# A change to a kernel

A Trainium2 kernel in raw Bass. Each change is traced through the code before it is run; then its result is given, and at the end why.

## The inputs

From the reference program:

~~~python
D_MODEL = 1024
BATCH = 1
SEQ = 256
DEPTH = 1
HEAD_DIM = 64
RWKV_HEADS = 12
RWKV_WIDTH = RWKV_HEADS * HEAD_DIM
DECAY_LORA = 64
ICLR_LORA = 64
GATE_LORA = 128
ATTN_GROUPS = ((128, 1), (512, 4), (2048, 16))
HEADS_PER_GROUP = 4
ATTN_HEADS = HEADS_PER_GROUP * len(ATTN_GROUPS)
ATTN_WIDTH = ATTN_HEADS * HEAD_DIM
ATTN_OUT_WIDTH = HEADS_PER_GROUP * HEAD_DIM
ATTN_BLOCK = 128
ROPE_THETA = 10000.0
D_FF = -(-8 * D_MODEL // (3 * 256)) * 256
SHIFT_WIDTH = 3 * RWKV_WIDTH + DECAY_LORA + ICLR_LORA + GATE_LORA
IN_WIDTH = SHIFT_WIDTH + 3 * ATTN_WIDTH + 2 * D_MODEL
NORM_EPS = 1e-6
GN_EPS = 64e-5
DEPTH_2 = 2
HEAD_DIM_2 = D_MODEL // 16
NSA_HEADS = 8
NSA_KV_GROUPS = 2
FOX_HEADS = 4
MOBA_HEADS = 4
MIX_WIDTH = (NSA_HEADS + FOX_HEADS + MOBA_HEADS) * HEAD_DIM_2
ROPE_DIM = HEAD_DIM_2 // 4
ROPE_THETA_2 = 500000.0
CMP_LEN = 32
CMP_STRIDE = 16
CMP_HIDDEN = 4 * HEAD_DIM_2
SLC_LEN = 64
SLC_TOPN = 8
WIN = 512
MOBA_BLOCK = 256
MOBA_TOPK = 3
QBLOCK = 128
def setup_inputs(seed=0):
    out = dict(first_inputs(seed))
    for name, value in second_inputs(seed + 1).items():
        if name != "x":
            out[name + "_2"] = value
    return out
def setup_inputs(seed=0):
    import zlib
    import numpy as np
    out = dict(_drawn_inputs(seed))
    spreads = {}
    factors = {'g_post_mix': 3.297,
     'w2': 8.0,
     'k_k': 3.583,
     'k_a': 2.856,
     'lnx_w': 4.956,
     'lnx_b': 8.0,
     'g_pre_ffn': 2.757,
     'g_post_ffn': 4.017,
     'norm_g_2': 3.259,
     'b_ada_2': 5.547,
     'fox_fbias_2': 64.0,
     'cmp_pos_2': 6.478}
    for name, (base, spread) in spreads.items():
        noise = np.random.default_rng([zlib.crc32(name.encode()), seed]).standard_normal(out[name].shape)
        drawn = base * np.exp(spread * noise) if base else spread * noise
        out[name] = __import__('jax').numpy.asarray(drawn.astype(out[name].dtype))
    for name, factor in factors.items():
        out[name] = (out[name] * factor).astype(out[name].dtype)
    return out
~~~

## The kernel

This version passes the check below. Parts that the changes do not touch are left out, as marked.

~~~python
import math
from contextlib import ExitStack
import numpy as np
import concourse.bass as bass
from concourse import mybir
F32 = mybir.dt.float32
I32 = mybir.dt.int32
ACT = mybir.ActivationFunctionType
ALU = mybir.AluOpType
AX = mybir.AxisListType
P = 128
D = 1024
S = 256
NT = S // P
KD = D // P
FF = 2816
FC = FF // 256
LAYERS = 2
HD = 64
SCALE = HD ** -0.5
RW = 768
PAIRS = RW // P
# ... lines 23 to 26 left out
SLOT = 4096
SHIFT_TILES = 20
# ... lines 29 to 35 left out
)
# ... lines 37 to 43 stand in the diff
LAYER_WIDTHS = (("b_ada", 72), ("norm_g", 3 * KD), ("fox_bias", 4), ("cmp_pos", 32), ("cmp_w2", 2 * 2 * HD))
# ... lines 45 to 50 left out
CONST_AT, CONST_N = columns(CONST_WIDTHS)
EARLY_AT, EARLY_N = columns(EARLY_WIDTHS)
PARAM_AT, PARAM_N = columns(PARAM_WIDTHS)
# ... lines 54 to 57 left out
    a, early = np.zeros((P, CONST_N), np.float32), np.zeros((P, EARLY_N - 2 * RW), np.float32)
# ... lines 59 to 65 left out
    row, col = i[:, None], i[None, :]
# ... lines 67 to 100 left out
    ang = (np.arange(S, dtype=np.float32)[None, :] * inv[i % half][:, None]).astype(np.float32)
# ... lines 102 to 111 left out
def cols(v):
    return np.asarray(v).reshape(-1, P).T
def k_tiles(w):
    kdim, n = w.shape
# ... lines 116 to 125 stand in the diff
        cols(g["lnx_w"][0]), cols(g["lnx_b"][0]),
    ], axis=1)
    assert params.shape == (P, PARAM_N)
    layers = np.stack([np.concatenate([
# ... lines 130 to 132 left out
    const, early = constants()
# ... lines 134 to 142 left out
        chunks = [
            np.concatenate([part(512, 640), part(640, 768), part(768, 896), part(1024, 1152)], 1),
            nq,
            part(1304, 1816),
            part(2076, 2588),
            np.concatenate([part(896, 1024), part(1152, 1280), part(1816, 2072)], 1),
            np.concatenate([part(2588, 2844), part(1280, 1304), part(2072, 2076)], 1),
        ]
        in2.append(np.concatenate([k_tiles(c) for c in chunks], 1))
# ... lines 152 to 155 left out
    up = [w.reshape(D, 2, FC, 256).transpose(2, 0, 1, 3).reshape(FC, KD, P, 512).transpose(0, 2, 1, 3).reshape(FC, P, SLOT) for w in up]
    down = [w.reshape(FC, 2, P, D).transpose(0, 2, 1, 3).reshape(FC, P, 2 * D) for w in down]
    return {
# ... lines 159 to 166 stand in the diff
        "in2": np.stack(in2),
        "cmp1": np.stack([k_tiles(g["cmp_w1_2"][l, i]) for l in range(LAYERS) for i in range(2)]),
# ... lines 169 to 179 stand in the diff
        self.engine, self.sem, self.base, self.n = engine, sem, 0, 0
# ... lines 181 to 183 left out
    def settle(self):
        self.engine.wait_ge(self.sem, self.base + self.n)
# ... lines 186 to 190 left out
def wait(engine, sem, value):
    if isinstance(value, int) and value <= 0:
        return
    engine.wait_ge(sem, value)
def build(nc, T, out, upto=99, probe=None):
    LAYERS_RUN = LAYERS if upto >= 9 else 0
    with ExitStack() as ctx:
        def sb(name, shape, dt=F32):
            return ctx.enter_context(nc.sbuf_tensor(name, shape, dt))
        def sem(name):
            return ctx.enter_context(nc.semaphore(name))
        const = sb("const", [P, CONST_N])
        params = sb("params", [P, PARAM_N])
        x = sb("x_res", [P, NT, D])
        xn = sb("xn", [P, NT, D])
        hT = sb("hT", [P, KD, S])
        ring = sb("ring", [P, 2, SLOT])
        ring_down = sb("ring_down", [P, 2, 2 * D])
        scratch = sb("scratch", [P, 3072])
        act_t = scratch[:, 0:1024].rearrange("p (b k n) -> p b k n", b=2, k=2)
# ... lines 211 to 219 stand in the diff
        cos2 = sb("cos2", [P, S])
        sin2 = sb("sin2", [P, S])
# ... lines 222 to 231 stand in the diff
        early = ring_down[:].rearrange("p b n -> p (b n)")
        lora = early[:, 0:2 * RW]
# ... lines 234 to 239 left out
        def PR(name, a=0, b=None):
            at, w = PARAM_AT[name]
            return params[:, at + a:at + (w if b is None else b)]
        def NOW(name, a=0, b=None):
            at, w = LAYER_AT[name]
            return now[:, at + a:at + (w if b is None else b)]
        def places(start, *widths):
            out = []
            for w in widths:
                out.append(arena[:, start:start + w])
                start += w
            assert start <= ARENA, start
            return out
# ... lines 253 to 270 left out
        sig, merged = arena[:, Z2:Z2 + 4096], arena[:, Z2 + 4096:Z2 + 6144]
# ... lines 272 to 278 left out
        kbuf = scratch[:, 1544:2056].rearrange("p (w n) -> p w n", w=2)
# ... lines 280 to 285 stand in the diff
        zb = zb.rearrange("p (i j g c) -> p i j g c", i=2, j=16, g=2)
# ... lines 287 to 290 left out
        pb = pb.rearrange("p (b n) -> p b n", b=4)
# ... lines 292 to 301 stand in the diff
        cm_evac = sem("cm_evac")
# ... lines 303 to 306 left out
        tm_full = sem("tm_full")
# ... lines 308 to 315 stand in the diff
        xn_ready = sem("xn_ready")
        ht_full = sem("ht_full")
        ht_act = sem("ht_act")
        ht_dve = sem("ht_dve")
        row_full = sem("row_full")
        row_ready = sem("row_ready")
        silu_ready = sem("silu_ready")
        act_ready = sem("act_ready")
        out_full = sem("out_full")
# ... lines 325 to 332 left out
        dve_step = sem("dve_step")
# ... lines 334 to 336 left out
        ang_ready = sem("ang_ready")
        trig_ready = sem("trig_ready")
        now_ready = sem("now_ready")
        ym_full = sem("ym_full")
# ... lines 341 to 391 left out
        pass_done = sem("pass_done")
# ... lines 393 to 395 left out
        gn_var = sem("gn_var")
# ... lines 397 to 435 left out
        def full_count(g, more=0):
            return 16 * (g // 2 + 1) + 8 * more
# ... lines 438 to 446 left out
        T1, Q1, R1 = tiles(["shift"] * SHIFT_TILES + ["rope1"] * 12,
                           [shifted[:, j * S:(j + 1) * S] for j in range(SHIFT_TILES)] + [qk1[:, j * S:(j + 1) * S] for j in range(12)])
        TG, _, _ = tiles(["sigmoid"] * 16, [sig[:, j * S:(j + 1) * S] for j in range(16)])
        T2, Q2, R2 = tiles(["rope2", "copy", "rope2", "rope2"] + ["rope2"] * 4 + ["copy"] * 4 + ["rope2"] * 4,
                           [cm2[:, j * S:(j + 1) * S] for j in range(16)])
        CM_G, CM_2 = len(T1), len(T1) + len(TG)
# ... lines 453 to 474 left out
        def _(sp):
            sp.dma_start(params[:], T["params"]).then_inc(s_params, 16)
            released = [None, None]
            def load(g, src, release):
                if released[0]:
                    wait(sp, *released[0])
# ... lines 481 to 548 stand in the diff
                    for c in range(2):
                        load(g + 4 + c, T["cmp1"][2 * l + c], (cmp_full, 2 * l + c + 1))
# ... lines 551 to 558 left out
            else:
                sp.wait_ge(y_ready, NT)
                sp.dma_start(out, xn[:]).then_inc(s_out, 16)
                sp.wait_ge(s_out, 16)
        @block.tensor
        def _(pe):
            mm = pe.matmul
# ... lines 566 to 584 stand in the diff
                    for k in range(2):
                        for t in range(NT):
                            last = pe.transpose(bank[4 + b][:, k * S + t * P:k * S + t * P + P],
# ... lines 588 to 593 stand in the diff
                              start=True, stop=True)
                last.then_inc(row_full, 1)
# ... lines 596 to 598 left out
            def ffn(g, f, n, more=0):
                def up(c, i=0):
                    w = chunk(g + c, more + i)
                    if c >= 2:
                        pe.wait_ge(act_ready, FC * f + c + i - 1)
# ... lines 604 to 632 left out
            def channel_major(g, table, base, rbase, more=0):
                def rotate(j):
                    kind, q, r, _ = table[j]
                    if r is None:
                        return
                    pe.wait_ge(cm_evac, base + j + 1)
                    wait(pe, rope_used, since(rbase, r - 1))
                    mm(bank[6 + r % 2][:, 0:S], K(kind), raw[:, q % 3, 1:S + 1], start=True, stop=True).then_inc(rope_full, 1)
                for j in range(len(table)):
                    if j % 4 == 0:
                        w = chunk(g + j // 4, more)
                    wait(pe, cm_evac, since(base, j - 1))
                    n = j % 4
                    for k in range(KD):
                        last = mm(bank[4 + j % 2][:, 0:S], w[:, k * 512 + n * P:k * 512 + n * P + P], hT[:, k, :],
                                  start=(k == 0), stop=(k == KD - 1))
                    last.then_inc(cm_full, 1)
                    if j:
                        rotate(j - 1)
                rotate(len(table) - 1)
# ... lines 653 to 659 left out
            def project(g, lhs, more=0):
                for h in range(2):
                    w = chunk(g + h, more)
                    for t in range(NT):
                        for k in range(KD):
                            last = mm(bank[2 * t + h], lhs(k, t), w[:, k * 512:(k + 1) * 512], start=(k == 0), stop=(k == KD - 1))
                    last.then_inc(out_full, 1)
# ... lines 667 to 696 left out
            def rwkv():
# ... lines 698 to 807 left out
                pe.wait_ge(pass_done, PAIRS // 2)
# ... lines 809 to 812 left out
                for n in range(3):
# ... lines 814 to 824 stand in the diff
# ... lines 825 to 830 left out
                    last.then_inc(ym_full, 1)
# ... lines 832 to 838 stand in the diff
                pe.wait_ge(row_ready, n + 1)
# ... lines 840 to 925 left out
# ... lines 926 to 941 stand in the diff
                attention1()
            if upto >= 4:
# ... lines 944 to 978 stand in the diff
                    else:
                        act.wait_ge(x_ready, 4 * n - 2 * (1 - t))
# ... lines 981 to 996 stand in the diff
                    if q is not None:
                        wait(act, cm_out, since(qbase, q - 2))
                        dest = raw[:, q % 3, 1:S + 1]
                    f(dest, bank[4 + j % 2][:, 0:S], ACT.Sigmoid if kind == "sigmoid" else ACT.Copy).then_inc(cm_evac, 1)
            def ffn(fn):
                def one(c, i=0):
                    act.wait_ge(up_full, FC * fn + c + i + 1)
                    wait(act, act_ready, FC * fn + c + i - 1 if c >= 2 else FC * fn)
                    f(silu[:, c % 2], bank[4 + 2 * (c % 2)], ACT.Silu).then_inc(silu_ready, 1)
                one(0)
                one(1)
                with act.Fori(0, FC - 3, 2) as i:
                    one(2, i)
                    one(3, i)
                one(FC - 1)
# ... lines 1012 to 1067 left out
            def mixer2(l):
# ... lines 1069 to 1085 left out
                f(cpt, bank[0][:, 0:S], ACT.Copy).then_inc(cpt_ready, 1)
                for i in range(NU + 4):
                    if i < NU:
                        act.wait_ge(s_max, U + i + 1)
                        c = 2 * (i % 4)
                        for q, (a, b) in enumerate(((0, P), (P, 384))):
                            last = f(pb[:, i % 4, a:b], pb[:, i % 4, a:b], ACT.Exp, bias=nb[:, c + q:c + q + 1], scale=SCALE,
                                     accum_out=rs[:, c + q:c + q + 1])
                        last.then_inc(p_raw, 1)
                    for pair, u in LAST_OF_PAIR.items():
# ... lines 1096 to 1108 stand in the diff
            if upto >= 2:
                for i in range(4):
                    act.wait_ge(tm_full, i + 1)
# ... lines 1112 to 1134 stand in the diff
                act.drain().then_inc(probe_go, 1)
        @block.vector
        def _(dve):
            v = Steps(dve, dve_step)
            tt, ts, stt = dve.tensor_tensor, dve.tensor_scalar, dve.scalar_tensor_tensor
            mod3 = mod[:].rearrange("p (s j k) -> p s j k", s=3, j=3)
            def angles():
                turn_hi = 6.28125
# ... lines 1143 to 1150 stand in the diff
                v.settle()
                for dst, quarter in ((sin2, 0.0), (cos2, 0.25)):
# ... lines 1153 to 1163 left out
                    v.settle()
                    last = ts(dst[:], posf, math.pi, -math.pi, ALU.min, ALU.max)
# ... lines 1166 to 1172 stand in the diff
                v(dve.reciprocal(stat[:, 6:8], stat[:, 4:6]))
                v.settle()
                for t in range(NT):
# ... lines 1176 to 1181 stand in the diff
                        last = ts(hT[:, k], bank[4 + b][:, (k % 2) * S:(k % 2 + 1) * S], mod_scale[:, sub, k:k + 1],
                                  mod[:, 24 * sub + k:24 * sub + k + 1], ALU.mult, ALU.add)
                last.then_inc(ht_dve, 1)
            def finish(n, source, value, rms):
                dve.wait_ge(source, value)
                dve.wait_ge(row_ready, n + 1)
# ... lines 1188 to 1196 left out
                for j in range(4):
                    wait(dve, x_ready, 4 * n + j - 1)
# ... lines 1199 to 1204 left out
            def channel_major(table, base, qbase, rbase):
                for j, (kind, q, r, dest) in enumerate(table):
                    if kind == "shift":
                        dve.wait_ge(cm_pre, q + 1)
# ... lines 1209 to 1225 stand in the diff
                    one(2, i)
                    one(3, i)
                one(FC - 1)
            def masked_max(dst, scores, mask, out):
                return dve.tensor_tensor_reduce(out=dst, in0=scores, in1=mask, scale=1.0, scalar=-3e38, op0=ALU.add, op1=ALU.max, accum_out=out)
            def attention1():
                def maxima(i):
                    dve.wait_ge(s1_full, i + 1)
                    wait(dve, s1_t, 3 * (i - 1))
# ... lines 1235 to 1239 left out
                    v.settle()
# ... lines 1241 to 1250 stand in the diff
                    wait(dve, s1_pv, i)
# ... lines 1252 to 1254 left out
            def rwkv():
# ... lines 1256 to 1265 left out
                for ps in range(PAIRS // 2):
# ... lines 1267 to 1272 left out
                    for lp in range(2):
# ... lines 1274 to 1288 left out
                        for h in range(2):
# ... lines 1290 to 1300 left out
                            tt(inv_x[:, 2 * m2:2 * m2 + 2], inv_x[:, 2 * m2:2 * m2 + 2], ident.unsqueeze(1).broadcast_to([P, 2, P]), ALU.add).then_inc(sc_ready, 1)
                    for j in range(len(LEVELS)):
                        for lp in range(2):
# ... lines 1304 to 1306 left out
                            if j == 0:
                                dve.wait_ge(y0_ready, 2 * (2 * ps + lp) + 2)
# ... lines 1309 to 1314 stand in the diff
                    dve.wait_ge(zt_full, ps + 1)
# ... lines 1316 to 1352 left out
            def merge():
                dve.wait_ge(cm_evac, CM_G + 16)
                for n in range(16):
                    dve.wait_ge(ym_full, n + 1)
                    if n < 8:
                        tt(merged[:, n * S:(n + 1) * S], bank[4 + n % 2][:, 0:S], sig[:, (8 + n) * S:(9 + n) * S], ALU.mult).then_inc(ym_read, 1)
                    else:
# ... lines 1360 to 1378 stand in the diff
                dve.tensor_copy(mod_gate[:, 1], mod3[:, 1, 2]).then_inc(mod_ready, 1)
            def mixer2(l):
                base, qbase, rbase, U = CM_2 + 16 * l, Q1 + Q2 * l, R1 + R2 * l, NU * l
                channel_major(T2, base, qbase, rbase)
                dve.wait_ge(swap_full, l + 1)
# ... lines 1384 to 1453 left out
                for i in range(NU + 2):
# ... lines 1455 to 1475 left out
                    if i >= 2:
                        u = i - 2
# ... lines 1478 to 1495 stand in the diff
                rwkv()
            if upto >= 5:
                merge()
# ... lines 1499 to 1511 stand in the diff
                    mixer2(l)
                    finish(3 + 3 * l, out_full, 4 + 2 * l, False)
# ... lines 1514 to 1518 left out
                dve.wait_ge(row_ready, 9)
                dve.wait_ge(xn_ready, 18)
                for t in range(NT):
                    tt(xn[:, t], xn[:, t], row[:], ALU.mult).then_inc(y_ready, 1)
# ... lines 1523 to 1525 left out
        def _(pool):
            g = Steps(pool, pool_step)
            tt, ts = pool.tensor_tensor, pool.tensor_scalar
            def channel_major(table, base, qbase):
                for j, (kind, q, _, _) in enumerate(table):
                    if q is None:
                        continue
                    pool.wait_ge(cm_evac, base + j + 1)
                    wait(pool, cm_out, since(qbase, q - 2))
# ... lines 1535 to 1541 stand in the diff
# ... lines 1542 to 1627 left out
def program(nc, arrays, upto=99, probe=None):
    T = {n: nc.dram_tensor(f"in_{n}", a.shape, mybir.dt.from_np(a.dtype), kind="ExternalInput").ap() for n, a in arrays.items()}
# ... lines 1630 to 1639 left out
~~~

## The check

Each version is built for the chip and then run in the instruction-level simulator with its race detector on. The run must end, and the outputs must be finite and agree with the reference within bounds. A version can fail by a data race, a semaphore race, a deadlock, NaN or inf, wrong values, a read of memory that it has not written, or a refusal by the build. The simulator fills memory that was never written with NaN and refuses most reads of bytes that still belong to an earlier tile.

## Change 1, to the kernel above

~~~diff
--- before.py
+++ after.py
@@ -37,7 +37,7 @@
 EARLY_WIDTHS = (("lora", 2 * RW), ("dilated", 3 * 384), ("score_mask", 512),
                 ("level1", P), ("level1_t", P), ("levels_t", len(LEVELS) * P))
 PARAM_WIDTHS = (
-    ("c", 2 * KD), ("b_ada1", 48), ("g_norm", 2 * KD), ("g_post", 2 * KD),
+    ("b_ada1", 48), ("g_norm", 2 * KD), ("g_post", 2 * KD),
     ("final_g", KD), ("mu", SHIFT_TILES), ("w0", 6), ("a0", 6), ("k_k", 6),
     ("k_a", 6), ("r_k", 6), ("lnx_w", 6), ("lnx_b", 6),
 )
@@ -116,10 +116,13 @@
     return np.ascontiguousarray(np.asarray(w).reshape(kdim // P, P, n).transpose(1, 0, 2).reshape(P, -1))
 def chunked(w, width=512):
     return np.stack([k_tiles(w[:, j:j + width]) for j in range(0, w.shape[1], width)])
+def rows_chunked(w):
+    k, n = w.shape
+    return np.ascontiguousarray(w.T.reshape(n // 512, 4, P, k).transpose(0, 2, 1, 3).reshape(n // 512, P, 4 * k))
 def layout(inp):
     g = {k: np.asarray(v) for k, v in inp.items()}
     params = np.concatenate([
-        cols(g["c"][0]), cols(g["c_2"][0]), cols(g["b_ada"][0]),
+        cols(g["b_ada"][0]),
         cols(g["g_pre_mix"][0]), cols(g["g_pre_ffn"][0]), cols(g["g_post_mix"][0]), cols(g["g_post_ffn"][0]),
         cols(g["final_g_2"]), cols(g["mu_shift"][0]), cols(g["w0"][0]),
         cols(g["a0"][0]), cols(g["k_k"][0]), cols(g["k_a"][0]), cols(g["r_k"][0].reshape(-1)),
@@ -159,8 +162,8 @@
         "const": const, "params": params, "layers": layers,
         "early": np.concatenate([np.concatenate([g["w2"][0], g["a2"][0]], 0), g["g2"][0], early], 1),
         "x": g["x"][0].reshape(NT, P, D).transpose(1, 0, 2).reshape(P, NT * D),
-        "pos": g["positions_2"],
-        "ada": np.concatenate([chunked(g["w_ada"][0])] + [chunked(g["w_ada_2"][l]) for l in range(LAYERS)]),
+        "pos": g["positions_2"], "c": g["c"], "c_2": g["c_2"],
+        "ada": np.concatenate([rows_chunked(g["w_ada"][0])] + [rows_chunked(g["w_ada_2"][l]) for l in range(LAYERS)]),
         "in1": chunked(first), "in1_v": k_tiles(v[:, 512:]), "gates1": chunked(np.concatenate([ga, gb], 1)),
         "w_a": chunked(g["w_a"][0]), "w_b": k_tiles(g["w_b"][0]), "w_out": chunked(g["w_out"][0]),
         "up": np.concatenate(up), "down": np.concatenate(down),
@@ -169,11 +172,14 @@
         "w_out2": np.concatenate([chunked(w_out2[l]) for l in range(LAYERS)]),
     }
 ADA1_CHUNKS, ADA2_CHUNKS = 12, 18
-G_MIX1 = ADA1_CHUNKS
-G_FFN1 = G_MIX1 + 19
+FIRST = 4
+G_MIX1 = FIRST
+G_ADA = G_MIX1 + 10
+G_GATES = G_ADA + ADA2_CHUNKS
+G_FFN1 = G_GATES + 9
 G_LAYER = G_FFN1 + FC
 MIX2_CHUNKS = 10
-PER_LAYER = ADA2_CHUNKS + 2 * FC + MIX2_CHUNKS
+PER_LAYER = 2 * FC + MIX2_CHUNKS
 assert G_LAYER % 2 == 0 and PER_LAYER % 2 == 0
 class Steps:
     def __init__(self, engine, sem):
@@ -211,9 +217,8 @@
         silu = scratch[:, 1024:2048].rearrange("p (b n) -> p b n", b=2)
         fin = scratch[:, 2048:3072].rearrange("p (t n) -> p t n", t=2)
         row = sb("row", [P, D])
-        silu_c = sb("silu_c", [P, 2 * KD])
         mod = sb("mod", [P, 72])
-        mod_raw = sb("mod_raw", [P, 72])
+        mod_raw = sb("mod_raw", [P, 3, 72])
         mod_scale = sb("mod_scale", [P, 3, KD])
         mod_gate = sb("mod_gate", [P, 3, KD])
         stat = sb("stat", [P, 48])
@@ -222,10 +227,9 @@
         raw = sb("raw", [P, 3, S + 2])
         pre = sb("pre", [P, 3, S])
         rot = sb("rot", [P, 2, S])
-        pos_i = hT[:, 7].bitcast(I32)
         now = sb("layer_now", [P, LAYER_N])
         mx, nb, rs, ri = (sb(n, [P, 24]) for n in ("mx", "neg_max", "row_sum", "row_scale"))
-        ARENA = 24200
+        ARENA = 24064
         arena = sb("arena", [P, ARENA])
         psum = ctx.enter_context(nc.psum_tensor("psum", [P, 8, 512], F32))
         bank = [psum[:, b, :] for b in range(8)]
@@ -280,6 +284,11 @@
         bbuf = scratch[:, 2056:2568].rearrange("p (w n) -> p w n", w=2)
         state = pre[:].rearrange("p a n -> p (a n)").rearrange("p (w c n) -> p w c n", w=2, c=3)
         trans = rot[:].rearrange("p a n -> p (a n)").rearrange("p (w c n) -> p w c n", w=2, c=2)
+        ada_tile = arena[:, 18304:22400].rearrange("p (b n) -> p b n", b=4)
+        c_row = arena[:, 22400:23424]
+        ada_slot = arena[:, 0:4 * SLOT].rearrange("p (b n) -> p b n", b=4)
+        c2_row, posf, ang, turns, pos_i = places(20000, D, S, S, S, S)
+        pos_i = pos_i.bitcast(I32)
         (cm2, v2, zb, gh, ghrep, kcmp, vblk, csm, cpt, lf8, f_pos, f_neg, pb, pt, o2, g2sig, ftmp, cst) = places(
             0, 4096, 1592, 1024, 128, 256, 16, 512, 256, 256, 256, 256, 256, 1536, 768, 2048, 48, 48, 64)
         v2 = v2.rearrange("p (t n) -> p t n", t=NT)
@@ -292,10 +301,13 @@
         pt = pt.rearrange("p (b n) -> p b n", b=2)
         g2sig = g2sig.rearrange("p (t n) -> p t n", t=2)
         ident = K("ident")
-        s_params, s_const, s_x, s_pos, s_lora, s_layers = (sem(n + "_loaded") for n in ("params", "const", "x", "pos", "lora", "layers"))
+        s_params, s_const, s_x, s_pos, s_lora, s_layers, s_c, s_c2 = (sem(n + "_loaded") for n in ("params", "const", "x", "pos", "lora", "layers", "c", "c2"))
         slot_full = [sem("slot0_full"), sem("slot1_full")]
         down_full = [sem("down0_full"), sem("down1_full")]
         ada_used = sem("ada_used")
+        apart_full = [sem(f"apart{b}_full") for b in range(4)]
+        apart_used = sem("apart_used")
+        sums_kept = sem("sums_kept")
         up_full = sem("up_full")
         down_done = sem("down_done")
         cm_full = sem("cm_full")
@@ -308,8 +320,6 @@
         tm_ready = sem("tm_ready")
         c_ready = sem("c_ready")
         mod_ready = sem("mod_ready")
-        mod_part = sem("mod_part")
-        mod_col = sem("mod_col")
         ss_ready = sem("ss_ready")
         ms_ready = sem("ms_ready")
         sd_ready = sem("sd_ready")
@@ -481,68 +491,82 @@
                 n = src.shape[-1]
                 sp.dma_start(ring[:, g % 2, 0:n], src).then_inc(slot_full[g % 2], 16)
                 released[:] = [released[1], release]
-            def ada(g, half_first, chunks, used):
-                two = T["ada"].rearrange("(c s) p n -> c s p n", s=2)
-                for s in range(2):
-                    load(g + s, two[half_first, s], (ada_used, used + s + 1))
-                with sp.Fori(1, chunks // 2) as i:
-                    for s in range(2):
-                        sp.wait_ge(ada_used, used + 2 * i + s - 1)
-                        sp.dma_start(ring[:, (g + s) % 2], two[half_first + i, s]).then_inc(slot_full[(g + s) % 2], 16)
-                released[:] = [(ada_used, used + chunks - 1), (ada_used, used + chunks)]
-            def ffn(g, f):
+            def ffn(g, f, with_ada=False):
+                def ada(c, i=0):
+                    if with_ada:
+                        for s in range(2):
+                            q, slot = 2 * (c - 2) + s, 2 * (c % 2) + s
+                            sp.wait_ge(apart_used, 32 + q - 3 + 2 * i)
+                            sp.dma_start(ada_slot[:, slot], T["ada"][ADA1_CHUNKS + q + 2 * i]).then_inc(apart_full[slot], 16)
                 def down(c, i=0):
                     wait(sp, down_done, FC * f + (c + i - 1 if c >= 2 else 0))
                     sp.dma_start(ring_down[:, c % 2], T["down"][FC * f + c + i]).then_inc(down_full[c % 2], 16)
                 for c in range(2):
                     load(g + c, T["up"][FC * f + c], (up_full, FC * f + c + 1))
                     down(c)
+                if with_ada:
+                    sp.wait_ge(out_full, 2)
                 with sp.Fori(0, FC - 3, 2) as i:
                     for c in (2, 3):
                         sp.wait_ge(up_full, FC * f + c + i - 1)
                         sp.dma_start(ring[:, (g + c) % 2], T["up"][FC * f + c + i]).then_inc(slot_full[(g + c) % 2], 16)
                         down(c, i)
+                        ada(c, i)
                 c = FC - 1
                 sp.wait_ge(up_full, FC * f + c - 1)
                 sp.dma_start(ring[:, (g + c) % 2], T["up"][FC * f + c]).then_inc(slot_full[(g + c) % 2], 16)
                 down(c)
+                ada(c)
                 released[:] = [(up_full, FC * f + FC - 1), (up_full, FC * f + FC)]
+            sp.dma_start(c_row, T["c"].broadcast_to([P, D])).then_inc(s_c, 16)
             load(0, T["ada"][0], (ada_used, 1))
+            load(1, T["ada"][1], (ada_used, 2))
+            sp.dma_start(x[:], T["x"].rearrange("p (t n) -> p t n", t=NT)).then_inc(s_x, 16)
             sp.dma_start(const[:], T["const"]).then_inc(s_const, 16)
-            sp.dma_start(x[:], T["x"].rearrange("p (t n) -> p t n", t=NT)).then_inc(s_x, 16)
-            load(1, T["ada"][1], (ada_used, 2))
-            sp.dma_start(early, T["early"]).then_inc(s_lora, 16)
-            sp.dma_start(pos_i, T["pos"].broadcast_to([P, S])).then_inc(s_pos, 16)
-            with sp.Fori(2, ADA1_CHUNKS, 2) as i:
-                for s in range(2):
-                    sp.wait_ge(ada_used, i + s - 1)
-                    sp.dma_start(ring[:, s], T["ada"][i + s]).then_inc(slot_full[s], 16)
-            released[:] = [(ada_used, ADA1_CHUNKS - 1), (ada_used, ADA1_CHUNKS)]
+            load(2, T["ada"][2], (ada_used, 3))
+            load(3, T["ada"][3], (ada_used, 4))
             g = G_MIX1
             for c in range(8 if upto >= 1 else 0):
                 load(g + c, T["in1"][c], (cm_full, 4 * (c + 1)))
+                for s in range(4):
+                    wait(sp, apart_used, 4 * c + s - 3)
+                    sp.dma_start(ada_tile[:, s], T["ada"][FIRST + c, :, s * D:(s + 1) * D]).then_inc(apart_full[s], 16)
+                if c == 2:
+                    sp.dma_start(early, T["early"]).then_inc(s_lora, 16)
+                    sp.dma_start(row[:], T["c_2"].broadcast_to([P, D])).then_inc(s_c2, 16)
             if upto >= 2:
                 load(g + 8, T["in1"][8], (tm_full, 2))
                 load(g + 9, T["in1_v"], (tm_full, 4))
+            last_ada = ADA1_CHUNKS + ADA2_CHUNKS * (LAYERS - 1)
+            if upto >= 3:
+                for c in range(2):
+                    load(G_ADA + c, T["ada"][last_ada + c], (ada_used, FIRST + c + 1))
+                with sp.Fori(1, ADA2_CHUNKS // 2) as i:
+                    two = T["ada"].rearrange("(c s) p n -> c s p n", s=2)
+                    for s in range(2):
+                        sp.wait_ge(ada_used, FIRST + 2 * i + s - 1)
+                        sp.dma_start(ring[:, s], two[last_ada // 2 + i, s]).then_inc(slot_full[s], 16)
+                released[:] = [(ada_used, FIRST + ADA2_CHUNKS - 1), (ada_used, FIRST + ADA2_CHUNKS)]
+            g = G_GATES
             for c in range(4 if upto >= 5 else 0):
-                load(g + 10 + c, T["gates1"][c], (cm_full, 32 + 4 * (c + 1)))
+                load(g + c, T["gates1"][c], (cm_full, 32 + 4 * (c + 1)))
             if upto >= 5:
-                load(g + 14, T["w_b"], (ym_full, 8))
+                load(g + 4, T["w_b"], (ym_full, 8))
             for c in range(2 if upto >= 5 else 0):
-                load(g + 15 + c, T["w_a"][c], (ym_full, 8 + 4 * (c + 1)))
+                load(g + 5 + c, T["w_a"][c], (ym_full, 8 + 4 * (c + 1)))
             for c in range(2 if upto >= 5 else 0):
-                load(g + 17 + c, T["w_out"][c], (out_full, c + 1))
+                load(g + 7 + c, T["w_out"][c], (out_full, c + 1))
             if upto >= 6:
-                sp.wait_ge(pass_done, PAIRS // 2)
-                ffn(G_FFN1, 0)
+                sp.wait_ge(gn_var, 1)
+                sp.dma_start(pos_i, T["pos"].broadcast_to([P, S])).then_inc(s_pos, 16)
+                ffn(G_FFN1, 0, True)
             if LAYERS_RUN:
                 with sp.Fori(0, LAYERS_RUN) as l:
                     released[:] = [(up_full, FC * (1 + 2 * l) - 1), (up_full, FC * (1 + 2 * l))]
-                    ada(G_LAYER, ADA1_CHUNKS // 2 + ADA2_CHUNKS // 2 * l, ADA2_CHUNKS, ADA1_CHUNKS + ADA2_CHUNKS * l)
                     sp.wait_ge(x_ready, 8 + 12 * l)
                     sp.dma_start(now[:], T["layers"][l]).then_inc(s_layers, 16)
-                    ffn(G_LAYER + 18, 1 + 2 * l)
-                    g = G_LAYER + 18 + FC
+                    ffn(G_LAYER, 1 + 2 * l)
+                    g = G_LAYER + FC
                     for c in range(4):
                         a, w = IN2_AT[c], 8 * IN2_WIDTHS[c]
                         load(g + c, T["in2"][l, :, a:a + w], (cm_full, 48 + 16 * l + 4 * (c + 1)))
@@ -566,19 +590,6 @@
             def chunk(g, more=0):
                 pe.wait_ge(slot_full[g % 2], full_count(g, more))
                 return up_slot(g)
-            def ada(g, chunks, which, used, more=0):
-                def one(c, i=0):
-                    w = chunk(g + c, more + i)
-                    wait(pe, mod_part, used + c + i - 1)
-                    for k in range(KD):
-                        last = mm(bank[6 + c % 2], silu_c[:, which + k:which + k + 1].broadcast_to([P, P]), w[:, k * 512:(k + 1) * 512],
-                                  start=(k == 0), stop=(k == KD - 1))
-                    last.then_inc(ada_used, 1)
-                one(0)
-                one(1)
-                with pe.Fori(0, chunks - 2, 2) as i:
-                    one(2, i)
-                    one(3, i)
             def transposes(n):
                 pe.wait_ge(xn_ready, 2 * n + 2)
                 for b in range(4):
@@ -588,6 +599,8 @@
                                                 xn[:, t, (2 * b + k) * P:(2 * b + k + 1) * P], ident)
                     last.then_inc(ht_full, 1)
             def gate_row(n, column):
+                if isinstance(n, int) and n == 0:
+                    pe.wait_ge(mod_ready, 2)
                 wait(pe, fin_read, 4 * n)
                 for k in range(KD):
                     last = mm(bank[k // 4][:, (k % 4) * P:(k % 4 + 1) * P], column[:, k:k + 1].broadcast_to([P, P]), ident,
@@ -814,11 +827,11 @@
                     last = mm(bank[5 + n], K("blockones"), sq[:, n * 512:(n + 1) * 512], start=True, stop=True)
                 last.then_inc(gn_var, 1)
             def merge():
-                w = chunk(G_MIX1 + 14)
+                w = chunk(G_GATES + 4)
                 pe.wait_ge(cm_evac, CM_G + 16)
                 for n in range(16):
                     if n >= 8 and n % 4 == 0:
-                        w = chunk(G_MIX1 + 15 + (n - 8) // 4)
+                        w = chunk(G_GATES + 5 + (n - 8) // 4)
                     if n == 8:
                         pe.wait_ge(gn_ready, PAIRS)
                     wait(pe, ym_read, n - 1)
@@ -832,7 +845,7 @@
             def mixer2(l):
                 n = 3 + 3 * l
                 more = PER_LAYER * l
-                g = G_LAYER + 18 + FC
+                g = G_LAYER + FC
                 base, qbase, rbase, U = CM_2 + 16 * l, Q1 + Q2 * l, R1 + R2 * l, NU * l
                 wait_ht(n)
                 channel_major(g, T2, base, rbase, more)
@@ -926,16 +939,11 @@
                 pe.wait_ge(o_ready, 8 * (l + 1))
                 project(g + 8, lambda k, t: o2[:, k * S + t * P:k * S + (t + 1) * P], more)
             pe.wait_ge(s_const, 16)
-            pe.wait_ge(c_ready, 1)
-            ada(0, ADA1_CHUNKS, 0, 0)
-            pe.wait_ge(mod_ready, 1)
-            gate_row(0, mod_gate[:, 0])
             transposes(0)
             if upto >= 1:
                 wait_ht(0)
                 channel_major(G_MIX1, T1, 0, 0)
             if upto >= 2:
-                pe.wait_ge(row_ready, 1)
                 token_major(G_MIX1 + 8, 512, (0, 1))
                 token_major(G_MIX1 + 9, 256, (2, 3))
             if upto >= 3:
@@ -944,35 +952,39 @@
                 rwkv()
             if upto >= 5:
                 pe.wait_ge(gn_ms, 1)
-                channel_major(G_MIX1 + 10, TG, CM_G, 0)
+                gate_row(0, mod_gate[:, 0])
+                channel_major(G_GATES, TG, CM_G, 0)
                 merge()
                 pe.wait_ge(ym_ready, 8)
-                project(G_MIX1 + 17, lambda k, t: merged[:, k * S + t * P:k * S + (t + 1) * P])
+                pe.wait_ge(row_ready, 1)
+                project(G_GATES + 7, lambda k, t: merged[:, k * S + t * P:k * S + (t + 1) * P])
             if upto >= 6:
+                transposes(1)
                 gate_row(1, mod_gate[:, 1])
-                transposes(1)
                 ffn(G_FFN1, 0, 1)
             if LAYERS_RUN:
                 with pe.Fori(0, LAYERS_RUN) as l:
                     more = PER_LAYER * l
-                    ada(G_LAYER, ADA2_CHUNKS, KD, ADA1_CHUNKS + ADA2_CHUNKS * l, more)
-                    pe.wait_ge(mod_ready, 2 + l)
+                    transposes(2 + 3 * l)
+                    pe.wait_ge(mod_ready, 3 + l)
                     gate_row(2 + 3 * l, mod_gate[:, 0])
-                    transposes(2 + 3 * l)
-                    ffn(G_LAYER + 18, 1 + 2 * l, 2 + 3 * l, more)
+                    ffn(G_LAYER, 1 + 2 * l, 2 + 3 * l, more)
+                    transposes(3 + 3 * l)
                     gate_row(3 + 3 * l, mod_gate[:, 1])
-                    transposes(3 + 3 * l)
                     mixer2(l)
+                    transposes(4 + 3 * l)
                     gate_row(4 + 3 * l, mod_gate[:, 2])
-                    transposes(4 + 3 * l)
-                    ffn(G_LAYER + 18 + FC + MIX2_CHUNKS, 2 + 2 * l, 4 + 3 * l, more)
+                    ffn(G_LAYER + FC + MIX2_CHUNKS, 2 + 2 * l, 4 + 3 * l, more)
                 gate_row(8, PR("final_g"))
             if probe:
                 pe.drain().then_inc(probe_go, 1)
         @block.scalar
         def _(act):
             f = act.activation
-            def norm(n, sub, rows=True):
+            def to_row(n):
+                act.wait_ge(row_full, n + 1)
+                f(row[:], psum[:, 0:2, :].rearrange("p b n -> p (b n)"), ACT.Copy).then_inc(row_ready, 1)
+            def norm(n, sub, mods=None, rows=True):
                 for t in range(NT):
                     if isinstance(n, int) and n == 0:
                         act.wait_ge(s_x, 16)
@@ -981,16 +993,18 @@
                     f(xn[:, t], x[:, t], ACT.Square, accum_out=stat[:, t:t + 1]).then_inc(ss_ready, 1)
                 act.wait_ge(ms_ready, n + 1)
                 f(stat[:, 4:6], stat[:, 2:4], ACT.Sqrt).then_inc(sd_ready, 1)
-                act.wait_ge(row_full, n + 1)
-                f(row[:], psum[:, 0:2, :].rearrange("p b n -> p (b n)"), ACT.Copy).then_inc(row_ready, 1)
                 if not rows:
+                    to_row(n)
                     return
+                act.wait_ge(mod_ready, mods)
                 for b in range(2):
                     act.wait_ge(ht_full, 4 * n + b + 1)
                     for k in (2 * b, 2 * b + 1):
                         last = f(hT[:, k], bank[4 + b][:, (k % 2) * S:(k % 2 + 1) * S], ACT.Identity,
                                  bias=mod[:, 24 * sub + k:24 * sub + k + 1], scale=mod_scale[:, sub, k:k + 1])
                 last.then_inc(ht_act, 1)
+                if not (isinstance(n, int) and n == 0):
+                    to_row(n)
             def channel_major(table, base, qbase):
                 for j, (kind, q, _, dest) in enumerate(table):
                     act.wait_ge(cm_full, base + j + 1)
@@ -1096,13 +1110,9 @@
                         if u + 4 == i:
                             act.wait_ge(pv_full, U + u + 1)
                             f(o2[:, pair * S:(pair + 1) * S], bank[O_BANK[pair % 2]][:, 0:S], ACT.Copy).then_inc(o_ready, 1)
-            act.wait_ge(s_params, 16)
-            f(silu_c[:], PR("c"), ACT.Silu).then_inc(c_ready, 1)
-            act.wait_ge(ang_ready, 1)
-            f(sin2[:], sin2[:], ACT.Sin)
-            f(cos2[:], cos2[:], ACT.Sin).then_inc(trig_ready, 1)
-            act.wait_ge(mod_ready, 1)
-            norm(0, 0)
+            act.wait_ge(s_c, 16)
+            f(c_row, c_row, ACT.Silu).then_inc(c_ready, 1)
+            norm(0, 0, 1)
             if upto >= 1:
                 act.wait_ge(raw_zero, 1)
                 channel_major(T1, 0, 0)
@@ -1112,23 +1122,32 @@
                     a, b = ((0, 512), (512, 768))[i // 2]
                     f(v1[:, i % 2, a:b], bank[i][:, 0:b - a], ACT.Copy).then_inc(tm_ready, 1)
             if upto >= 3:
+                act.wait_ge(s_c2, 16)
+                f(row[:], row[:], ACT.Silu).then_inc(c_ready, 1)
                 attention1()
             if upto >= 4:
                 rwkv()
             if upto >= 5:
+                f(c2_row, row[:], ACT.Copy).then_inc(c_ready, 1)
+                act.wait_ge(ada_used, FIRST + ADA2_CHUNKS)
+                act.wait_ge(c_ready, 3)
+                to_row(0)
                 channel_major(TG, CM_G, 0)
                 rms_of_output(0, out_full, 2)
             if upto >= 6:
-                norm(1, 1)
+                norm(1, 1, 2)
+                act.wait_ge(ang_ready, 1)
+                f(sin2[:], sin2[:], ACT.Sin)
+                f(cos2[:], cos2[:], ACT.Sin).then_inc(trig_ready, 1)
                 ffn(0)
                 rms_of_output(1, down_done, FC)
             if LAYERS_RUN:
                 with act.Fori(0, LAYERS_RUN) as l:
-                    norm(2 + 3 * l, 0)
+                    norm(2 + 3 * l, 0, 3 + l)
                     ffn(1 + 2 * l)
-                    norm(3 + 3 * l, 1)
+                    norm(3 + 3 * l, 1, 3 + l)
                     mixer2(l)
-                    norm(4 + 3 * l, 2)
+                    norm(4 + 3 * l, 2, 3 + l)
                     ffn(2 + 2 * l)
                 norm(8, 0, rows=False)
             if probe:
@@ -1143,8 +1162,7 @@
                 turn_lo = 2 * math.pi - turn_hi
                 magic = 1.5 * 2.0 ** 23
                 dve.wait_ge(s_pos, 16)
-                dve.wait_ge(s_const, 16)
-                posf, ang, m = hT[:, 0], hT[:, 1], hT[:, 2]
+                m = turns
                 v(dve.tensor_copy(posf, pos_i))
                 v.settle()
                 v(ts(ang, posf, K("inv_freq2"), None, ALU.mult))
@@ -1166,7 +1184,35 @@
                     v(last)
                     v.settle()
                 dve.nop().then_inc(ang_ready, 1)
-            def norm(n, sub, rows=True):
+            def dot(weights, c_of, out):
+                return dve.tensor_tensor_reduce(out=weights, in0=weights, in1=c_of, scale=1.0, scalar=0.0, op0=ALU.mult, op1=ALU.add, accum_out=out)
+            def ada_first(j):
+                if j % 4 == 0:
+                    dve.wait_ge(slot_full[j // 4 % 2], full_count(j // 4))
+                last = dot(ring[:, j // 4 % 2, (j % 4) * D:(j % 4 + 1) * D], c_row, mod_raw[:, 0, j:j + 1])
+                if j % 4 == 3:
+                    last.then_inc(ada_used, 1)
+            def ada_beside(j):
+                dve.wait_ge(apart_full[j % 4], 16 * (j // 4 + 1))
+                dot(ada_tile[:, j % 4], c_row, mod_raw[:, 0, 4 * FIRST + j:4 * FIRST + j + 1]).then_inc(apart_used, 1)
+            def ada_last(tiles):
+                for j in tiles:
+                    if j % 4 == 0:
+                        dve.wait_ge(slot_full[j // 4 % 2], full_count(G_ADA + j // 4))
+                    last = dot(ring[:, j // 4 % 2, (j % 4) * D:(j % 4 + 1) * D], row[:], mod_raw[:, LAYERS, j:j + 1])
+                    if j % 4 == 3:
+                        last.then_inc(ada_used, 1)
+            def ada_next(c, i=0):
+                sums = pre[:, c % 2, 0:8]
+                for s in range(2):
+                    slot = 2 * (c % 2) + s
+                    dve.wait_ge(apart_full[slot], 128 + 16 * ((c - 2) // 2 + 1) + 8 * i)
+                    for j in range(4):
+                        last = dot(ada_slot[:, slot, j * D:(j + 1) * D], c2_row, sums[:, 4 * s + j:4 * s + j + 1])
+                    last.then_inc(apart_used, 1)
+                dve.wait_ge(apart_used, 32 + 2 * (c - 1) + 2 * i)
+                dve.tensor_copy(mod_raw[:, 1, bass.ds(8 * (c - 2) + 8 * i, 8)], sums).then_inc(sums_kept, 1)
+            def norm(n, sub, rows=True, ahead=None):
                 dve.wait_ge(ss_ready, 2 * n + 2)
                 ts(stat[:, 2:4], stat[:, 0:2], 1.0 / D, EPS, ALU.mult, ALU.add).then_inc(ms_ready, 1)
                 dve.wait_ge(sd_ready, n + 1)
@@ -1176,6 +1222,8 @@
                     ts(xn[:, t], x[:, t], stat[:, 6 + t:7 + t], None, ALU.mult).then_inc(xn_ready, 1)
                 if not rows:
                     return
+                if ahead:
+                    ahead()
                 for b in range(2, 4):
                     dve.wait_ge(ht_full, 4 * n + b + 1)
                     for k in (2 * b, 2 * b + 1):
@@ -1209,17 +1257,22 @@
                         stt(dest, pre[:, q % 3], PR("mu", j, j + 1), raw[:, q % 3, 1:S + 1], ALU.mult, ALU.add).then_inc(cm_out, 1)
                     elif r is not None:
                         sin = K("sin1") if kind == "rope1" else sin2[:]
-                        dve.wait_ge(trig_ready, 1)
+                        if kind == "rope2":
+                            dve.wait_ge(trig_ready, 1)
                         dve.wait_ge(rope_full, rbase + r + 1)
                         tt(rot[:, r % 2], bank[6 + r % 2][:, 0:S], sin, ALU.mult).then_inc(rope_used, 1)
                         dve.wait_ge(rope_used, rbase + r + 1)
                         dve.wait_ge(cm_pre, qbase + q + 1)
                         tt(dest, rot[:, r % 2], pre[:, q % 3], ALU.add).then_inc(cm_out, 1)
-            def ffn(fn):
+                    if table is T1:
+                        ada_beside(j)
+            def ffn(fn, with_ada=False):
                 def one(c, i=0):
                     dve.wait_ge(silu_ready, FC * fn + c + i + 1)
                     wait(dve, down_done, FC * fn + c + i - 1 if c >= 2 else FC * fn)
                     tt(act_t[:, c % 2].rearrange("p k n -> p (k n)"), silu[:, c % 2], bank[5 + 2 * (c % 2)], ALU.mult).then_inc(act_ready, 1)
+                    if with_ada and c >= 2:
+                        ada_next(c, i)
                 one(0)
                 one(1)
                 with dve.Fori(0, FC - 3, 2) as i:
@@ -1241,10 +1294,12 @@
                     v(dve.tensor_reduce(mx[:, c + 6:c + 8], mx[:, c:c + 6].rearrange("p (q g) -> p q g", q=2), AX.X, ALU.max))
                     v.settle()
                     ts(nb[:, 2 * (i % 2):2 * (i % 2) + 2], mx[:, c + 6:c + 8], -SCALE, None, ALU.mult).then_inc(s1_max, 1)
+                dve.wait_ge(c_ready, 2)
                 maxima(0)
                 for i in range(4):
                     if i < 3:
                         maxima(i + 1)
+                    ada_last(range(6 * i, 6 * i + 6))
                     dve.wait_ge(s1_exp, i + 1)
                     c = 2 * (i % 2)
                     dve.reciprocal(ri[:, c:c + 2], rs[:, c:c + 2]).then_inc(s1_scale, 1)
@@ -1309,6 +1364,8 @@
                             if j < len(LEVELS) - 1:
                                 v(tt(flat(inv_x), flat(inv_x), bank[2 + lp], ALU.subtract))
                             tt(flat(inv_y), flat(inv_y), bank[4 + lp], ALU.subtract).then_inc(xy_ready, 1)
+                        ada_last(range(24 + 16 * ps + 3 * j, 24 + 16 * ps + 3 * j + 3))
+                    ada_last(range(24 + 16 * ps + 15, 24 + 16 * ps + 16))
                     dve.wait_ge(hg_full, ps + 1)
                     gt = kr[:, :, :, 1].rearrange("p w h n -> p (w h) n")
                     tt(gt, bank[3].rearrange("p (w n) -> p w n", w=4), gt, ALU.add).then_inc(g_ready, 1)
@@ -1360,19 +1417,9 @@
                         j = n - 8
                         wait(dve, ym_ready, j - 1)
                         tt(ytmp[:, n % 2], bank[4 + n % 2][:, 0:S], sig[:, j * S:(j + 1) * S], ALU.mult).then_inc(ym_read, 1)
-            def mod_columns(chunks, used):
-                with dve.Fori(0, chunks // 2) as i:
-                    for s in range(2):
-                        dve.wait_ge(ada_used, used + s + 1 + 2 * i)
-                        diag = silu[:, s].rearrange("p (n m) -> p n m", n=4)
-                        tt(diag, bank[6 + s].rearrange("p (n m) -> p n m", n=4), ident.unsqueeze(1).broadcast_to([P, 4, P]), ALU.mult).then_inc(mod_part, 1)
-                        dve.wait_ge(mod_part, used + s + 1 + 2 * i)
-                        dve.tensor_reduce(mod_raw[:, bass.ds(8 * i + 4 * s, 4)], diag, AX.X, ALU.add).then_inc(mod_col, 1)
             def mod_layer(l):
-                mod_columns(ADA2_CHUNKS, ADA1_CHUNKS + ADA2_CHUNKS * l)
-                dve.wait_ge(mod_col, ADA1_CHUNKS + ADA2_CHUNKS * (l + 1))
                 dve.wait_ge(s_layers, 16 * (l + 1))
-                v(tt(mod[:], mod_raw[:], NOW("b_ada"), ALU.add))
+                v(tt(mod[:], mod_raw[:, bass.ds(l + 1, 1)].rearrange("p o n -> p (o n)"), NOW("b_ada"), ALU.add))
                 v.settle()
                 v(stt(mod_scale[:], mod3[:, :, 1], 1.0, NOW("norm_g").rearrange("p (s k) -> p s k", s=3), ALU.add, ALU.mult))
                 v(ts(mod_gate[:, 0:3:2], mod3[:, 0:3:2, 2], 0.5, None, ALU.mult))
@@ -1478,18 +1525,23 @@
                         dve.wait_ge(t_full, U + u + 1)
                         wait(dve, pv_full, behind(U, u - 1))
                         dve.tensor_copy(pt[:, u % 2], bank[T_BANK[u % 2]][:, 0:384]).then_inc(t_ready, 1)
-            angles()
+            dve.wait_ge(c_ready, 1)
+            for j in range(4 * FIRST):
+                ada_first(j)
+            dve.wait_ge(s_params, 16)
+            dve.wait_ge(ada_used, FIRST)
+            v(tt(mod[:, 0:16], mod_raw[:, 0, 0:16], PR("b_ada1", 0, 16), ALU.add))
+            v.settle()
+            stt(mod_scale[:, 0], mod3[:, 0, 1], 1.0, PR("g_norm", 0, KD), ALU.add, ALU.mult).then_inc(mod_ready, 1)
             dve.wait_ge(s_const, 16)
-            mod_columns(ADA1_CHUNKS, 0)
-            dve.wait_ge(mod_col, ADA1_CHUNKS)
-            dve.wait_ge(s_params, 16)
-            v(tt(mod[:, 0:48], mod_raw[:, 0:48], PR("b_ada1"), ALU.add))
-            v.settle()
-            v(stt(mod_scale[:, 0:2], mod3[:, 0:2, 1], 1.0, PR("g_norm").rearrange("p (s k) -> p s k", s=2), ALU.add, ALU.mult))
-            tt(mod_gate[:, 0:2], mod3[:, 0:2, 2], PR("g_post").rearrange("p (s k) -> p s k", s=2), ALU.mult).then_inc(mod_ready, 1)
             norm(0, 0)
             if upto >= 1:
                 channel_major(T1, 0, 0, 0)
+                dve.wait_ge(apart_used, 4 * 8)
+                v(tt(mod[:, 16:48], mod_raw[:, 0, 16:48], PR("b_ada1", 16, 48), ALU.add))
+                v.settle()
+                v(stt(mod_scale[:, 1], mod3[:, 1, 1], 1.0, PR("g_norm", KD, 2 * KD), ALU.add, ALU.mult))
+                tt(mod_gate[:, 0:2], mod3[:, 0:2, 2], PR("g_post").rearrange("p (s k) -> p s k", s=2), ALU.mult).then_inc(mod_ready, 1)
             if upto >= 3:
                 attention1()
             if upto >= 4:
@@ -1499,13 +1551,14 @@
                 finish(0, out_full, 2, True)
             if upto >= 6:
                 norm(1, 1)
-                ffn(0)
+                angles()
+                ffn(0, True)
+                dve.wait_ge(sums_kept, ADA2_CHUNKS // 2)
                 finish(1, down_done, FC, True)
             if LAYERS_RUN:
                 with dve.Fori(0, LAYERS_RUN) as l:
                     v.enter(l, DVE_STEPS_PER_LAYER)
-                    mod_layer(l)
-                    norm(2 + 3 * l, 0)
+                    norm(2 + 3 * l, 0, ahead=lambda: mod_layer(l))
                     ffn(1 + 2 * l)
                     finish(2 + 3 * l, down_done, FC * (2 + 2 * l), False)
                     norm(3 + 3 * l, 1)
@@ -1535,7 +1588,8 @@
                     if kind == "shift":
                         tt(pre[:, q % 3], raw[:, q % 3, 0:S], raw[:, q % 3, 1:S + 1], ALU.subtract).then_inc(cm_pre, 1)
                     else:
-                        pool.wait_ge(trig_ready, 1)
+                        if kind == "rope2":
+                            pool.wait_ge(trig_ready, 1)
                         cos = K("cos1") if kind == "rope1" else cos2[:]
                         tt(pre[:, q % 3], raw[:, q % 3, 1:S + 1], cos, ALU.mult).then_inc(cm_pre, 1)
             def add(n):
~~~

### Trace

1. Hunks, in order.
- `PARAM_WIDTHS` and `params` lose `c` (16 columns).
- `rows_chunked` re-lays `ada`; `c`, `c_2` become DRAM inputs.
- Chunk numbers: `FIRST`, `G_ADA`, `G_GATES`, new `PER_LAYER`.
- SBUF: `silu_c` gone, `mod_raw` is [P,3,72], `ARENA` 24064, `pos_i` leaves `hT`.
- Arena views `ada_tile`, `c_row`, `ada_slot`, `c2_row`, `posf`, `ang`, `turns`, `pos_i`.
- Semaphores `s_c`, `s_c2`, `apart_full[4]`, `apart_used`, `sums_kept`; `mod_part`, `mod_col` gone.
- SP queue: new load order.
- PE: `ada` gone, `gate_row` after `transposes`, `gate_row(0)` after `rwkv`.
- ACT: `to_row`, `mods`, later Sin.
- DVE: `dot` helpers, `ahead`, later `angles`; Pool: `trig_ready` only for rope2.

2. Layout of `ada`. `w.T.reshape(n // 512, 4, P, k)` puts weight row (chunk, j, p) in partition p at j*1024. Tile j of `dot` yields sum over k of c[k]*w[k, 128j+p], the value `mod[:, j]` needs. Chunk width is 4*1024 = 4096 = `SLOT`. Layer 0 uses chunks 12..29 and layer 1 chunks 30..47; `last_ada` = 30, and `two[15 + i, s]` for i = 1..8 gives 32..47. All match `mod_raw[:, 1]` and `mod_raw[:, 2]`.

3. Ring numbering. G_MIX1 = 4, G_ADA = 14, G_GATES = 32, G_FFN1 = 41, G_LAYER = 52, PER_LAYER = 32; the assert holds. `full_count(G_ADA + j // 4)` begins at 16*8 = 128 in slot 0: the eighth load of slot 0 is number 14. G_ADA is even, so `j // 4 % 2` names the right slot. For reuse, i = 1, s = 0 waits `ada_used` 5, the fifth increment, made when chunk 14 is consumed. The last SP values 21, 22 are passed to `released`. Closes.

4. Do the 72 last-layer tiles all run? Attention does 4*6 = 24. Each of three passes does 3 per level and one more. `early` is 1536+1152+512+128+128+128L = 3456+128L floats, and it lives in `ring_down` of 4096 floats, so L is at most 5. The counts fit L = 5: 15+1 per pass, 24+48 = 72, 18 increments, `ada_used` = 22. The `LEVELS` line itself is left out; the filled buffer and the constant 15 agree on five.

5. `ada_beside`. SP for tile j = 4c+s waits `apart_used` at 4c+s-3 = j-3, met when tile j-4 in that slot is done. DVE waits 16*(j//4+1). Last trip j = 31 waits 128. Can SP stall PE? At c, SP has already issued `in1[c]` before waiting for tile 4c-1's consumer. DVE tile 4c-1 may need `rotate(4c-1)`, which PE issues after the matmuls of tile 4c, in chunk c, already loaded. No cycle. Release for `in1[c]` is `cm_full` 4(c-1), also reachable.

6. `ada_next` during ffn 0. FC = 11: the loop has i = 0,2,4,6 with c = 2,3, then c = 10. SP sends q+2i: c=2,i=0 gives 0,1; c=3,i=6 gives 14,15; c=10 gives 16,17. Waits: q=4 asks for 33, the first consumption of slot 0. DVE waits 144 first, plus 8*i = 16 per trip; c=10 waits 128+80 = 208, slot 0's fifth load. `apart_used` wait for the sums: c=2 gives 34, c=3,i=6 gives 48, c=10 gives 50. Destination columns 8*(c-2)+8*i run 0..64 plus 8. `sums_kept` ends at 9 = `ADA2_CHUNKS // 2`. Closes.

7. Is `ada_slot`, arena 0..16383, free when SP writes it? SP waits `out_full` 2: PE has finished `project`, which follows `ym_ready` 8, hence the DVE merge. Those reads of `sig` and `merged` are ordered. The mixer list sums to 13416 and overlaps, but its printed writers run in `mixer2`, after `sums_kept`. Whether Pool initialises any of those buffers once beforehand is in left-out lines.

8. `row` holds c_2 early. DMA writes it at c = 2; ACT waits `s_c2`, applies Silu, `c_ready` 2; DVE waits 2 before `ada_last`. ACT copies to `c2_row` and waits both `ada_used` 22 and `c_ready` 3 before `to_row(0)`, so neither reader of `row` is overtaken. DVE reads `c2_row` after `finish(0)`, which waits `row_ready` 1, itself after `c_ready` 3. Ordered.

9. Later tiles in the arena: `c2_row` 20000..21023, `posf`, `ang`, `turns`, `pos_i` to 22047; `ada_tile` ends at 22400 and `c_row` at 23424. No overlap with `ada_slot`, and old contents there are consumed by `apart_used` 32. The places of `rwkv` buffers are left out. SP reaches the `pos_i` load after the `w_out` loads, behind `ym_full` 16, and after `gn_var`, which also covers the removed `pass_done` wait, since PE waits `pass_done` before it.

10. Did DVE lose an order on `mod_scale[:, 0]`? ACT no longer waits `mod_ready` before the squares, and the writer is not wrapped in `v`. DVE reads it only after `ht_full`, which PE gives after `xn_ready` 2, incremented by a DVE instruction later than the `stt`; the Trainium skill's VectorE queue is strict FIFO. It also says the DRAIN alone does not protect such a read, so the semaphore round trip is what closes it.

11. Row and modulation counts. `mod_ready`: 1 after 16 columns, 2 after T1, 3+l per layer; ACT asks 1, 2, 3+l; PE asks 2 before `gate_row(0)` and 3+l in the loop. `row_ready` reaches 9 through `to_row(0)` to `to_row(8)`. In the loop DVE issues `xn` before `mod_layer`, so `transposes` proceeds, then PE waits `mod_ready`. `now` arrives after `x_ready` 8+12l, with SP not waiting on `mod_ready`. No cycle.

12. PSUM. `gate_row(0)` writes banks 0,1 after `gn_ms`, and PE has waited `pass_done`; `project` uses banks 0..3 and waits `row_ready` 1. `transposes(1)` uses banks 4..7, `gate_row(1)` banks 0,1 behind `fin_read` 4. Separate banks, each with its wait.

13. `angles` after `norm(1, 1)`: `s_pos` is waited, `s_const` was waited earlier by DVE. ACT takes `ang_ready` after `to_row(1)`; PE issues `gate_row(1)` on `fin_read` 4, so both advance. rope2 users wait `trig_ready`; rope1 uses constants.

14. Space and step counts: -16 -16 +144 -136 = -24 floats, smaller. The printed `places` lists end at 13416 and 22048. The per-layer `v` calls are the same three in `mod_layer`, so `DVE_STEPS_PER_LAYER` stands. `dot` reads SBUF operands starting at partition 0.

15. Weighing: no counted fault. The riskiest new access is the `ada_slot` load over arena 0..16383, closed for printed readers by `sp.wait_ge(out_full, 2)`; next is `c2_row`, whose older occupants are unseen. The forecast is a pass, with the remaining doubt on a race in those unseen regions.

Verdict before the run: it passes the check (chance of passing: 72 in 100).

### Result

The version failed with a data race.

~~~text
RaceCondition: Single-core race (core 0)
READ(mod_scale) without proper synchronization with prior op WRITE(mod_scale) which is DVE instruction #904, but this READ is only synchronized with DVE instructions through #903.
Prior Instruction I-6036 : DVE TensorScalarPtr wait:S[dve_step]>=R[DVE_tmp_6033] out=[dt.float32@mod_scale_set:[[24, 128], [1, 24]]] in=[dt.float32@mod_set+8:[[72, 128], [24, 3], [1, 8]], 1, dt.float32@layer_now_set+72:[[388, 128], [1, 24]]] op0=AluOpType.add reverse0=False op1=AluOpType.mult reverse1=False apply_transpose=False is_tensor_scalar_addr=False is_scalar_tensor_tensor=True is_tensor_tensor_scan=False negate_second_output=False  update:S[dve_step]++1
Current Instruction I-6044 : DVE TensorScalarPtr wait:S[ht_full]>=R[DVE_tmp_6041] out=[dt.float32@hT_set+1024:[[2048, 128], [1, 256]]] in=[dt.float32@psum_set+3072:[[4096, 128], [1, 256]], dt.float32@mod_scale_set+4:[[24, 128], [1, 1]], dt.float32@mod_set+4:[[72, 128], [1, 1]]] op0=AluOpType.mult reverse0=False op1=AluOpType.add reverse1=False apply_transpose=False is_tensor_scalar_addr=False is_scalar_tensor_tensor=False is_tensor_tensor_scan=False negate_second_output=False 
~~~

## Trying a fix

In the message, DVE #904 (I-6036) is the `stt` in `mod_layer` that writes `mod_scale`; I-6044 is the `ts` in `norm` that reads its column 4 for `hT[:, 4]`, waiting only on `ht_full`. Before the change PE reached `transposes(2 + 3 * l)` after waiting `mod_ready`, so `ht_full` carried that order. Now `norm` issues `xn`, then `ahead()`, while PE transposes before its `mod_ready` wait: `ht_full` covers only DVE work up to `xn`. The inner `v.settle()` covers the write of `mod`, which leaves #903 as the limit. The line `norm(2 + 3 * l, 0, ahead=lambda: mod_layer(l))`, with that PE swap, set it off. A repair needs a wait that covers #904, or an explicit drain, before the read; settling after `ahead()` keeps the overlap. `norm(0, 0)` issues `xn` after its write, and `attention1` settles before `norm(1, 1)`.

~~~diff
--- before.py
+++ after.py
@@ -1225,4 +1225,5 @@
                 if ahead:
                     ahead()
+                    v.settle()
                 for b in range(2, 4):
                     dve.wait_ge(ht_full, 4 * n + b + 1)
~~~

The new wait asks `dve_step` for every counted step so far, the `stt` on `mod_scale` and the `ts` on `mod_gate` included, so the read can no longer pass the write. `settle` adds no step, so `DVE_STEPS_PER_LAYER` stands, and both awaited instructions are already issued, so no cycle arises. No space changes. The remaining risk is a fault later in the layer loop, past the point the first run reached, where every `gate_row` moved behind its transposes. Chance of passing: 85 in 100.

The patched version passed the check.

The run confirms the diagnosis: `v.settle()` after `ahead()` cures the reported race, and no fault shows behind it in the layer loop. The patched version was not run on a chip. The settle also awaits the `ts` into `mod_gate`, which this read does not need, but the early `xn` and the transposes beside `mod_layer` stay.

## Why change 1 failed

The rule, from the message and the VectorE skill page: same-engine program order does not order a read after a write. Before the change, `mod_layer(l)` preceded `norm`, so the `xn_ready` round trip began after the write.

On a chip, the page's stale scalar read vanished with one intervening DVE op. Here two intervene, the `ts` into `mod_gate` and the `tensor_copy`, so that measurement points to the checker alone objecting. This kernel was not run on a chip.

The trace in hindsight. Step 11 passed over the fault. It wrote "In the loop DVE issues `xn` before `mod_layer`, so `transposes` proceeds" and tested that order only for a cycle. The same sentence shows that `ht_full` can no longer cover what `mod_layer` writes.

Step 10 asked the right question, but only of the first norm, where the `xn_ready` round trip does close it. The loop's norm differs: the printed `if ahead:` stands after the `xn_ready` increments, and asking the same question there would have shown the gap that the patched version closes.

Step 14 compared the three `v` calls as a count and not by what their settles cover. Step 15 then put the remaining doubt on unseen arena regions, while the fault lay in printed lines. The numbers in steps 3, 5, 6, 9 and 14 recount correctly.

To carry over. When a block of writes is moved behind the instruction that starts a semaphore round trip on the same Vector queue, recheck each later read that relied on that round trip. It covers only writes up to the increments that the other engine had waited for when it answered. Here PE's `mod_ready` wait, had it stayed before the transposes, would have covered the moved writes too.
